# A change to a kernel

A Trainium2 kernel in Tile. Each change is traced through the code before it is run; then its result is given, and at the end why.

## The inputs

From the reference program:

~~~python
D_MODEL = 1024
BATCH = 1
SEQ = 256
DEPTH = 2
RET_HEADS = 4
RET_DK = 64
RET_DV = 128
RET_CHUNK = 128
ROPE_BASE = 10000.0
POOL_GROUPS = 4
POOL_DIM = 128
POOL_WINDOWS = (2, 4, 8, 16)
GDN_HEADS = 4
GDN_DK = 128
GDN_DV = 128
GDN_CONV = 4
GDN_CHUNK = 64
BRANCH_W = 512
N_BRANCH = 3
MOE_GROUPS = 4
MOE_EXPERTS_PER_GROUP = 4
MOE_TOP_K = 2
MOE_HIDDEN = 512
N_EXPERTS = MOE_GROUPS * MOE_EXPERTS_PER_GROUP
DEEPNORM_ALPHA = (2 * DEPTH) ** 0.25
DEEPNORM_BETA = (8 * DEPTH) ** -0.25
LN_EPS = 1e-5
RMS_EPS = 1e-6
IN_SIZES = (RET_HEADS * RET_DK, RET_HEADS * RET_DK, RET_HEADS * RET_DV, RET_HEADS * RET_DV,
            POOL_GROUPS * POOL_DIM,
            GDN_HEADS * GDN_DK, GDN_HEADS * GDN_DK, GDN_HEADS * GDN_DV, GDN_HEADS * GDN_DV,
            GDN_HEADS, GDN_HEADS,
            N_BRANCH * D_MODEL)
IN_COLS = sum(IN_SIZES)
kernel_name = "hybrid_retention_pool_gdn_hiermoe_deepnorm"
~~~

The reference program's inputs, by name, type and shape:

~~~text
x: float32 [1, 256, 1024]
w_in: float32 [2, 1024, 7176]
pool_w: float32 [2, 4, 128, 128]
pool_scale: float32 [2, 512]
conv_w: float32 [2, 4, 1536]
A_log: float32 [2, 4]
dt_bias: float32 [2, 4]
gdn_norm_w: float32 [2, 128]
w_branch: float32 [2, 3, 512, 1024]
w_out: float32 [2, 1024, 1024]
ln1_g: float32 [2, 1024]
ln1_b: float32 [2, 1024]
router_coarse_w: float32 [2, 1024, 4]
router_coarse_b: float32 [2, 4]
router_fine_w: float32 [2, 1024, 16]
router_fine_b: float32 [2, 16]
w_gate: float32 [2, 16, 1024, 512]
w_up: float32 [2, 16, 1024, 512]
w_down: float32 [2, 16, 512, 1024]
ln2_g: float32 [2, 1024]
ln2_b: float32 [2, 1024]
~~~

## The kernel

This version passes the check below. Parts that the changes do not touch are left out, as marked.

~~~python
import math
from contextlib import ExitStack
import numpy as np
import concourse.bass as bass
import concourse.tile as tile
from concourse import mybir
from concourse._compat import with_exitstack
F32 = mybir.dt.float32
F32R = mybir.dt.float32r
I32 = mybir.dt.int32
BF16 = mybir.dt.bfloat16
AF = mybir.ActivationFunctionType
ALU = mybir.AluOpType
AX = mybir.AxisListType
ET = mybir.EngineType
PSUM = bass.MemoryType.PSUM
P = 128
T = 256
D = 1024
DEPTH = 2
ALPHA = (2 * DEPTH) ** 0.25
LN_EPS = 1e-5
RMS_EPS = 1e-6
WINDOWS = (2, 4, 8, 16)
SLOTS = 32
NE = 16
BIG = 1e30
COL = {"rqk": 0, "rv": 512, "rg": 1024, "pu": 1536, "gq": 2048, "gk": 2560, "gv": 3072, "gz": 3584,
       "ba": 4096, "gate": 4104}
GROUPS = (0, 2, 1, 3)
CONST = {}
CONST_W = 0
for _n, _w in (("ident", P), ("sel8", 8), ("selr", 20), ("sel4", 4), ("tri", P), ("ones", P), ("iota", P), ("before", 80),
               ("quad", 4), ("mhalf", 16)):
    CONST[_n] = (CONST_W, _w)
    CONST_W += _w
FIRST_W = CONST["tri"][0]
# ... lines 38 to 45 left out
def make_consts():
    c = np.zeros((P, CONST_W), np.float32)
    def put(name, a):
        o, w = CONST[name]
        c[:, o:o + w] = np.asarray(a, np.float64).reshape(P, w)
# ... lines 51 to 59 left out
    put("ones", np.ones((P, P)))
    put("iota", np.broadcast_to(np.arange(1, P + 1), (P, P)))
    t = np.arange(256)[None, :]
    band = []
# ... lines 64 to 79 left out
    put("sel8", j % 32 == np.arange(8)[None, :])
    put("selr", j % 32 == np.array(list(GROUPS) + [4 + 4 * g + f for g in GROUPS for f in range(4)])[None, :])
    put("sel4", j == 32 * np.arange(4)[None, :])
    return c
@with_exitstack
def trunk(ctx: ExitStack, tc: tile.TileContext, x, w_in, pool_w, pool_scale, conv_w, A_log, dt_bias, gdn_norm_w,
# ... lines 86 to 89 left out
    cpool = ctx.enter_context(tc.tile_pool(name="cpool", bufs=1))
    pool = ctx.enter_context(tc.tile_pool(name="pool", bufs=1))
    pa = ctx.enter_context(tc.tile_pool(name="pa", bufs=4, space=PSUM))
    pt = ctx.enter_context(tc.tile_pool(name="pt", bufs=3, space=PSUM))
    pg_ = ctx.enter_context(tc.tile_pool(name="pg", bufs=1, space=PSUM))
    uid = [0]
    def mk(shape, tag, dt=F32, bufs=1, pool_=None):
        uid[0] += 1
        return (pool_ or pool).tile(shape, dt, tag=tag, name=f"{tag}_{uid[0]}", bufs=bufs)
    def ps_a():
        return mk([P, 512], "a", bufs=4, pool_=pa)
    turn = [0]
    def ps_t():
        turn[0] += 1
        if turn[0] > 0 and turn[0] % 4 == 0:
            return mk([P, 512], "g", bufs=1, pool_=pg_)
        return mk([P, 512], "t", bufs=3, pool_=pt)
    def ps4():
        return ps_t().rearrange("p (h i) -> p h i", h=4)
    def ps2():
        return ps_t().rearrange("p (h i) -> p h i", h=2)
    def page(tag, dt=F32, bufs=1, n=1024):
        return mk([P, n], tag, dt, bufs)
    def h4(t):
        return t.rearrange("p (h i) -> p h i", h=4)
    def bh4(t):
        return t.rearrange("p (b h i) -> p b h i", b=2, h=4)
    def dump(name, ap):
        if name in dbg:
            nc.gpsimd.dma_start(dbg[name], ap)
    def small(tag, shape, dt=F32, bufs=1):
        return mk(shape, "s_" + tag, dt, bufs)
    xt = cpool.tile([P, 2, D], F32, name="xt")
    cst = cpool.tile([P, DENSE_0], F32, name="cst")
    for b in range(2):
        nc.sync.dma_start(xt[:, b, :], x[0, b * P:(b + 1) * P, :])
        if b == 0:
            nc.sync.dma_start(cst[:, 0:FIRST_W], consts[:, 0:FIRST_W])
    R = [mk([P, 2048], f"R{i}") for i in range(5)]
    Mb = [mk([P, 2048], f"M{i}") for i in range(10)]
    T16 = mk([P, 2048], "T16")
    toks = [T16[:, 0:1024], T16[:, 1024:2048]]
    whs, wls = [], []
    def nxt(slots):
        slots.append(slots.pop(0))
        return slots[-1]
    def slots(dt):
        return [mk([P, 2048], n, dt) for n in ("X1", "X2", "W0", "W1")]
    def C(name):
        o, w = CONST[name]
        if o < DENSE_0:
            return cst[:, o:o + w]
        if o < DENSE_1:
            return Mb[8][:, o - DENSE_0:o - DENSE_0 + w]
        return Mb[9][:, o - DENSE_1:o - DENSE_1 + w]
    ident, lt, maskd, tri, ones = C("ident"), C("lt"), C("maskd"), C("tri"), C("ones")
    sel8, selr, sel4 = C("sel8"), C("selr"), C("sel4")
    mlev = C("mlev").rearrange("p (l i) -> p l i", l=6)
    iota = C("iota")
    band0 = C("band")[:, 0:1024].rearrange("p (g t) -> p g t", g=4)
    band1 = C("band")[:, 1024:1536].rearrange("p (g t) -> p g t", g=4)
# ... lines 151 to 153 left out
    chan = cpool.tile([P, 104], F32, name="chan")
    trib = cpool.tile([P, P], BF16, name="trib")
    onesb = cpool.tile([P, P], BF16, name="onesb")
    def load_prep():
        nc.sync.dma_start(cst[:, FIRST_W:], consts[:, FIRST_W:DENSE_0])
        prep = page("zs", bufs=2, n=512)
        nc.sync.dma_start(prep[0:96, 0:P], conv_w.rearrange("l i (c p) -> (l i c) p", p=P))
        nc.sync.dma_start(prep[96:104, 0:P], pool_scale.rearrange("l (g p) -> (l g) p", p=P))
        pch = ps_t()
        nc.vector.tensor_copy(trib, tri)
        nc.vector.tensor_copy(onesb, ones)
        nc.tensor.transpose(pch[:, 0:104], prep[0:104, 0:P], ident[0:104, 0:104])
        nc.vector.tensor_copy(chan, pch[:, 0:104])
    ring = list(R)
    def pieces(src, cond=None):
        r = ring.pop(0)
        ring.append(r)
        views, at = [], 0
        for piece in r if type(r) is tuple else (r,):
            k = piece.shape[1] * src.shape[1] // 2048
            views.append(piece.rearrange("p (a b) -> p a b", a=k))
            if cond is None:
                nc.sync.dma_start(views[-1], src[:, at:at + k, :])
            else:
                nc.sync.dma_start(views[-1], src[:, at:at + k, :], cond=cond)
            at += k
        return views
    def unit(src):
        return pieces(src)[0]
    def rows(ap2):
        return ap2.rearrange("(p k) c -> p k c", p=P)
    def kp(ap2):
        return ap2.rearrange("(k p) c -> p k c", p=P)
    last_pow = [None]
    def rstd_of(src_var, n, eps, tag):
        ve = small(tag + "v", [P, n])
        nc.vector.tensor_scalar_add(ve, src_var, eps)
        r = small(tag, [P, n])
        last_pow[0] = nc.gpsimd.tensor_tensor(r, ve, C("mhalf")[:, 0:n], op=ALU.pow)
        return r
    def layer_norm(b, halves, g_bc, b_bc):
        st = small("lnst", [P, 2, 6], bufs=2)
        mv = small("lnmv", [P, 2], bufs=2)
        for c in range(2):
            nc.vector.bn_stats(st[:, c, :], halves[c])
        nc.vector.bn_aggr(mv, st)
        r = rstd_of(mv[:, 1:2], 1, LN_EPS, "lnr")
        on_dve = (0, 1) if b else (0,)
        if b == 0:
            nmr = small("nmr", [P, 1])
# ... lines 204 to 215 left out
    def bcast(t, src, n):
        nc.gpsimd.dma_start(t[:, 0:n], src.to_broadcast([P, n]))
        return t[:, 0:n]
    def transpose_rows(src, b, evac):
        s = src.rearrange("p (c k) -> p k c", k=8)
        for q in range(2):
            p = ps4()
            for j in range(4):
                nc.tensor.transpose(p[:, j, :], s[:, 4 * q + j, :], ident)
            evac(p, slice(4 * q, 4 * q + 4), slice(b * P, (b + 1) * P))
    def split_evac(hi, lo):
        def f(p, ks, ts_):
            nc.scalar.copy(hi[:, ks, ts_], p)
            nc.vector.tensor_sub(lo[:, ks, ts_], p, hi[:, ks, ts_])
        return f
    def split_w(src, n=None):
        wh = nxt(whs)
        wl = nxt(wls)
        h, lo = (wh, wl) if n is None else (w.rearrange("p (k n) -> p k n", n=n) for w in (wh, wl))
        nc.scalar.copy(h, src)
        nc.vector.tensor_sub(lo, src, h)
        return wh, wl
    def mm3(acc, hi, lo, wh, wl, first, last):
        nc.tensor.matmul(acc, hi, wh, start=first, stop=False)
        nc.tensor.matmul(acc, lo, wh, start=False, stop=False)
        nc.tensor.matmul(acc, hi, wl, start=False, stop=last)
    def mh(t):
        return t[:, None, :].to_broadcast([P, 4, P])
    def flat(v):
        return v.rearrange("p a b -> p (a b)")
    tbs = [slice(0, P), slice(P, T)]
    for l in range(DEPTH):
# ... lines 248 to 253 left out
        def proj(c0):
            acc = [ps_a(), ps_a()]
            for hf in range(2):
                u = unit(rows(w_in[l])[:, 4 * hf:4 * hf + 4, c0:c0 + 512])
                for q in range(2):
                    wh, wl = split_w(flat(u[:, 2 * q:2 * q + 2, :]))
                    for kk in range(2):
                        k = 4 * hf + 2 * q + kk
                        s = slice(kk * 512, kk * 512 + 512)
                        for b in range(2):
                            mm3(acc[b], xh[:, k, tbs[b]], xl[:, k, tbs[b]], wh[:, s], wl[:, s], k == 0, k == 7)
            return acc
# ... lines 266 to 283 left out
                    def w(i):
                        c = l * 48 + i * 12 + ci * 4 + h
                        return chan[:, c:c + 1]
# ... lines 287 to 292 left out
        K = gdn_conv("gk", 1, h4(Mb[0][:, 0:1024]))
        Q = gdn_conv("gq", 0, h4(Mb[0][:, 1024:2048]))
        V = gdn_conv("gv", 2, h4(Mb[5][:, 0:1024]))
        def sm(tag, shape=None):
            return small(tag, shape or [P, 2, 4])
# ... lines 298 to 314 left out
        def bc2(t):
            return t[:, None, :].to_broadcast([P, 2, 4])
# ... lines 317 to 336 left out
        for s, src in ((0, K), (1, Q)):
# ... lines 338 to 360 left out
        U, E = bh4(Mb[1][:, 0:1024]), bh4(Mb[1][:, 1024:2048])
# ... lines 362 to 366 left out
        pg = ps_t()[:, 0:8]
# ... lines 368 to 442 left out
        WT = bh4(Mb[0][:, 0:1024])
        UU = U
# ... lines 445 to 454 left out
        GO = bh4(Mb[5][:, 0:1024])
# ... lines 456 to 496 left out
        def new_y():
            return mk([P, 4, T], "yh", F32R), mk([P, 4, T], "yl", F32R)
        def lift(r, yh, yl):
            first = mixed[0] is None
            if first:
# ... lines 502 to 509 left out
            for half in range(2):
# ... lines 511 to 517 left out
                for b in range(2):
                    if first:
                        nc.vector.tensor_tensor(mixed[b][:, s], acc[b][half], gates[b][:, s], op=ALU.mult)
                    else:
                        nc.vector.tensor_tensor(gates[b][:, s], acc[b][half], gates[b][:, s], op=ALU.mult)
                        (nc.gpsimd if r == 0 else nc.vector).tensor_add(mixed[b][:, s], mixed[b][:, s], gates[b][:, s])
        def transpose_y(src, b, yh, yl):
            p = ps4()
            for h in range(4):
                nc.tensor.transpose(p[:, h, :], src[:, h, :], ident)
            nc.scalar.copy(yh[:, :, tbs[b]], p)
            nc.vector.tensor_sub(yl[:, :, tbs[b]], p, yh[:, :, tbs[b]])
        acc = proj(COL["rqk"])
# ... lines 531 to 533 left out
        acc = proj(COL["rv"])
# ... lines 535 to 576 left out
        acc = proj(COL["rg"])
# ... lines 578 to 586 left out
        acc = proj(COL["pu"])
# ... lines 588 to 593 left out
        yh, yl = new_y()
# ... lines 595 to 614 left out
        yh, yl = new_y()
# ... lines 616 to 618 left out
        acc = proj(COL["gz"])
# ... lines 620 to 627 left out
        yh, yl = new_y()
# ... lines 629 to 638 left out
        acc = [[ps_a(), ps_a()], [ps_a(), ps_a()]]
        for u4 in range(4):
            u = unit(rows(w_out[l])[:, 2 * u4:2 * u4 + 2, :])
            ws = [split_w(u[:, kk, :]) for kk in range(2)]
            order = [(kk, b) for kk in range(2) for b in range(2)] if u4 < 3 else [(kk, b) for b in range(2) for kk in range(2)]
            for kk, b in order:
                k = 2 * u4 + kk
                wh, wl = ws[kk]
                for half in range(2):
                    s = slice(half * 512, half * 512 + 512)
                    mm3(acc[b][half], mxh[:, k, tbs[b]], mxl[:, k, tbs[b]], wh[:, s], wl[:, s], k == 0, k == 7)
        for b in range(2):
            for half in range(2):
                s = slice(half * 512, half * 512 + 512)
                nc.vector.scalar_tensor_tensor(xt[:, b, s], xt[:, b, s], ALPHA, acc[b][half], op0=ALU.mult, op1=ALU.add)
            layer_norm(b, [xt[:, b, 0:512], xt[:, b, 512:1024]], lng, lnb)
        dump(f"x1_{l}", xt)
        acc = [[ps_a(), ps_a()], [ps_a(), ps_a()]]
        aid = small("row", [P, P])
        nc.gpsimd.tensor_scalar_mul(aid, ident, ALPHA)
        def start_acc(b, half, after=None):
            with tc.issue_after(after.ins) if after else ExitStack():
                nc.tensor.matmul(acc[b][half], aid, xt[:, b, half * 512:half * 512 + 512], start=True, stop=False)
        start_acc(0, 0)
        wr = small("wsm", [P, 8, 32])
        nc.vector.memset(wr, 0.0)
        nc.gpsimd.dma_start(wr[:, :, 0:4], rows(rc_w[l]))
        nc.gpsimd.dma_start(wr[:, :, 4:20], rows(rf_w[l]))
        rbn, rb = small("rbn", [P, 20]), small("rb", [P, 20])
        nc.gpsimd.dma_start(rbn[:, 0:4], rc_b[l:l + 1, :].to_broadcast([P, 4]))
        nc.gpsimd.dma_start(rbn[:, 4:20], rf_b[l:l + 1, :].to_broadcast([P, 16]))
        for at, g in enumerate(GROUPS):
            nc.gpsimd.tensor_copy(rb[:, at:at + 1], rbn[:, g:g + 1])
            nc.gpsimd.tensor_copy(rb[:, 4 + 4 * at:8 + 4 * at], rbn[:, 4 + 4 * g:8 + 4 * g])
        X1, X2, W0, W1 = slots(F32)
        xT = X1.rearrange("p (k t) -> p k t", k=8)
        def ev32(p, ks, ts_):
            nc.scalar.copy(xT[:, ks, ts_], p)
        for b in range(2):
            transpose_rows(xt[:, b, :], b, ev32)
        p = ps_t()
        for i in range(2):
            for j in range(4):
                k = 4 * i + j
                nc.tensor.matmul(p[32 * j:32 * j + 32, 0:T], wr[:, k, :], xT[:, k, :],
                                 start=i == 0, stop=i == 1, tile_position=(0, 32 * j))
        part = page("zs", bufs=2, n=512)
        nc.vector.tensor_copy(part[:, 0:T], p[:, 0:T])
        plg = ps_t()[:, 0:40].rearrange("p (b c) -> p b c", b=2)
        for b in range(2):
            routed = nc.tensor.matmul(plg[:, b, :], part[:, tbs[b]], selr, start=True, stop=True)
        lg = small("lg", [P, 2, 20])
        nc.vector.tensor_tensor(lg, plg, rb[:, None, :].to_broadcast([P, 2, 20]), op=ALU.add)
        start_acc(0, 1, routed)
        def b4(t):
            return t[:, :, None].to_broadcast([P, 2, 4])
        lg5 = lg.rearrange("p b (g e) -> p (b g) e", g=5)
        other = lg5[:, :, None, :].to_broadcast([P, 10, 4, 4])
        own = lg5[:, :, :, None].to_broadcast([P, 10, 4, 4])
        ge, gt = (page("ul", bufs=2, n=160).rearrange("p (b x) -> p b x", b=2) for _ in range(2))
        beat = small("beat", [P, 2, 5, 4])
        nc.vector.tensor_tensor(ge.rearrange("p b (g e o) -> p (b g) e o", g=5, e=4), other, own, op=ALU.is_ge)
        nc.vector.tensor_tensor(gt.rearrange("p b (g e o) -> p (b g) e o", g=5, e=4), other, own, op=ALU.is_gt)
        nc.vector.tensor_tensor(ge, ge, C("before")[:, None, :].to_broadcast([P, 2, 80]), op=ALU.mult)
        nc.vector.tensor_tensor(ge, ge, gt, op=ALU.max)
        nc.vector.tensor_reduce(beat.rearrange("p b g e -> p (b g e)"),
                                ge.rearrange("p b (x o) -> p (b x) o", o=4), axis=AX.X, op=ALU.add)
        ohg = small("ohg", [P, 2, 4])
        nc.vector.tensor_scalar(ohg, beat[:, :, 0, :], 0.0, None, op0=ALU.is_equal)
        fine = beat[:, :, 1:5, :]
        og = ohg[:, :, :, None].to_broadcast([P, 2, 4, 4])
        sel = small("sel", [P, 2, 4, 4], BF16)
        for b in range(2):
            nc.vector.scalar_tensor_tensor(sel[:, b].rearrange("p e g -> p g e"), fine[:, b], 1.5, og[:, b],
                                           op0=ALU.is_lt, op1=ALU.mult)
        sel = sel.rearrange("p b e g -> p (b e g)")
        pp = ps_t()[:, 0:48]
        nc.tensor.matmul(pp[:, 0:32], trib, sel, start=True, stop=False)
        nc.tensor.matmul(pp[:, 16:32], onesb, sel[:, 0:16], start=False, stop=True)
        nc.tensor.matmul(pp[:, 32:48], onesb, sel[:, 0:16], start=True, stop=False)
        counted = nc.tensor.matmul(pp[:, 32:48], onesb, sel[:, 16:32], start=False, stop=True)
        start_acc(1, 0, counted)
        pos = small("pos", [P, 2, 16])
        nc.vector.scalar_tensor_tensor(pos.rearrange("p b e -> p (b e)"), pp[:, 0:32], 1.0, sel, op0=ALU.add, op1=ALU.mult)
        G2 = page("t2", bufs=2, n=512).rearrange("p (i b e s) -> p i b e s", i=2, b=2, e=4)
        gT2 = mk([P, 2, T], "t2", F32R, 2)
        def quad_slots(q):
            G = G2[:, q % 2]
            if q == 0:
                for b in range(2):
                    nc.vector.tensor_tensor(G[:, b], pos[:, b, 0:4, None].to_broadcast([P, 4, SLOTS]),
                                            iota[:, None, 0:SLOTS].to_broadcast([P, 4, SLOTS]), op=ALU.is_equal)
            else:
                for b in range(2):
                    for e in range(4):
                        nc.gpsimd.tensor_scalar(G[:, b, e, :], iota[:, 0:SLOTS], pos[:, b, 4 * q + e:4 * q + e + 1], None,
                                                op0=ALU.is_equal)
            return [G[:, b].rearrange("p e s -> p (e s)") for b in range(2)]
        xks = [xt[:, b, :].rearrange("p (c k) -> p k c", k=8) for b in range(2)]
        xgs = [X1[:, 1024 * i:1024 * i + 1024].rearrange("p (k s) -> p k s", k=8) for i in range(2)]
        def gather(dst, picks, ks, turns, at=None):
            at = ks[0] if at is None else at
            p = ps_t()
            width = dst.shape[2]
            view = p[:, 0:len(ks) * width].rearrange("p (k s) -> p k s", s=width)
            for i, k in enumerate(ks):
                for b in range(2):
                    done = nc.tensor.matmul(view[:, i, :], xks[b][:, k, :], picks[b], start=b == 0, stop=b == 1)
            if turns % 2:
                nc.vector.tensor_copy(dst[:, at:at + len(ks), :], view)
            else:
                nc.scalar.copy(dst[:, at:at + len(ks), :], view)
            return done
        Gq = quad_slots(0)
        cnt = small("cnt", [P, 16], I32)
        nc.vector.tensor_copy(cnt, pp[:, 32:48])
        for i in range(4):
            done = gather(xgs[0], Gq, [2 * i, 2 * i + 1], i)
        start_acc(1, 1, done)
        scratch = page("zs", bufs=2, n=512)[:, 0:128]
        oh1, oh2, dif = (scratch[:, 32 * i:32 * i + 32].rearrange("p (b g e) -> p b g e", b=2, g=4)
                         for i in range(3))
        mx, ce, pg = small("mx", [P, 2]), small("ce", [P, 2, 4]), small("pg", [P, 2])
        e2, w1 = small("e2", [P, 2]), small("w1", [P, 2])
        for b in range(2):
            nc.vector.scalar_tensor_tensor(oh1[:, b], fine[:, b], 0.0, og[:, b], op0=ALU.is_equal, op1=ALU.mult)
            nc.vector.scalar_tensor_tensor(oh2[:, b], fine[:, b], 1.0, og[:, b], op0=ALU.is_equal, op1=ALU.mult)
        nc.vector.tensor_reduce(mx, lg[:, :, 0:4], axis=AX.X, op=ALU.max)
        nc.vector.tensor_sub(dif, oh2, oh1)
        nc.vector.tensor_sub(ce, lg[:, :, 0:4], b4(mx))
        nc.vector.tensor_mul(dif, dif, lg[:, :, 4:20].rearrange("p b (g e) -> p b g e", g=4))
        nc.scalar.activation(ce, ce, AF.Exp)
        nc.vector.tensor_reduce(e2, dif.rearrange("p b g e -> p b (g e)"), axis=AX.X, op=ALU.add)
        nc.vector.tensor_reduce(pg, ce, axis=AX.X, op=ALU.add)
        nc.scalar.activation(e2, e2, AF.Exp)
        ahead = small("brk", [P, 2])
        nc.scalar.activation(ahead, e2, AF.Silu)
        nc.vector.reciprocal(pg, pg)
        nc.vector.tensor_scalar_add(w1, e2, 1.0)
        nc.vector.reciprocal(w1, w1)
        nc.vector.tensor_mul(w1, w1, pg)
        nc.vector.tensor_mul(e2, e2, w1)
        comb = small("comb", [P, 2, 4, 4])
        for b in range(2):
            nc.vector.tensor_scalar_mul(oh1[:, b], oh1[:, b], w1[:, b:b + 1])
        for b in range(2):
            nc.vector.scalar_tensor_tensor(comb[:, b].rearrange("p e g -> p g e"), oh2[:, b], e2[:, b:b + 1], oh1[:, b],
                                           op0=ALU.mult, op1=ALU.add)
        comb = comb.rearrange("p b e g -> p b (e g)")
        dump(f"comb{l}", comb)
        spv = nc.values_load_multi_w_load_instructions(cnt[0:1, :], engines=[ET.SP], min_val=0, max_val=T)[1]
        dense_ring = list(ring)
        halves = (page("mix0"), mk([P, 1024], "W2"))
        ring[:] = [Mb[i] for i in (0, 1, 2, 3, 4, 8, 7, 9, 6, 5)] + ring + [halves, W0, W1, X2, T16]
        held = len(ring)
        units = []
        def expert_unit(i):
            e, j = divmod(i, 6)
            we_ = GROUPS[e % 4] * 4 + e // 4
            if j < 4:
                src = rows((w_up if j % 2 else w_gate)[l, we_])[:, 4 * (j // 2):4 * (j // 2) + 4, :]
            else:
                src = kp(w_down[l, we_])[:, 2 * (j - 4):2 * (j - 4) + 2, :]
            units.append([v[:, k, :] for v in pieces(src, spv[e] > 0 if i >= held else None) for k in range(v.shape[1])])
        def fetch(upto):
            while len(units) < min(upto, 6 * NE):
                expert_unit(len(units))
        hh, hoT = (page("ul", bufs=2, n=512) for _ in range(2))
        y = page("yh")
        gg = small("wsm", [P, 2, P])
        nc.gpsimd.memset(hh, 0.0)
        nc.gpsimd.memset(y, 0.0)
        gu = mk([P, 512], "g", bufs=1, pool_=pg_)
        turn[0] = -100000
        def weigh(hi, lo, src, w):
            nc.scalar.activation(hi, src, AF.Identity, scale=w)
            nc.vector.scalar_tensor_tensor(lo, src, w, hi, op0=ALU.mult, op1=ALU.subtract)
        def picks(eng, e, base):
            for b in range(2):
                eng.tensor_scalar(gg[:, b, :], iota, float(base), pos[:, b, e:e + 1], op0=ALU.add, op1=ALU.is_equal)
        def slot_turn(e, n):
            goT = mk([P, 512], "zs", F32R, 2)[:, 0:T]
            wo = small("wo", [P, 1])
            p = ps_t()
            for j in range(P // n):
                out = p[n * j:n * j + n]
                for b in range(2):
                    nc.tensor.matmul(out[:, tbs[b]], gg[:, b, 0:n], ident, start=True, stop=True, tile_position=(0, n * j))
                for b in range(2):
                    nc.tensor.matmul(out[:, T:T + 1], gg[:, b, 0:n], comb[:, b, e:e + 1], start=b == 0, stop=b == 1,
                                     tile_position=(0, n * j))
            nc.vector.tensor_copy(goT, p[:, 0:T])
            nc.vector.tensor_copy(wo, p[:, T:T + 1])
            return goT, wo
        def gathered(n):
            xo = []
            for i in range(2):
                xo.append(page("zs", bufs=2, n=512)[:, 0:4 * n].rearrange("p (k s) -> p k s", k=4))
                gather(xo[i], [gg[:, b, 0:n] for b in range(2)], list(range(4 * i, 4 * i + 4)), i, 0)
            return [xo[k // 4][:, k % 4, :] for k in range(8)]
        def overflow_64(e, light=False):
            u = units[6 * e:6 * e + 6]
            xo = gathered(64)
            p = ps_t()
            for k in range(8):
                for j in range(2):
                    nc.tensor.matmul(p[64 * j:64 * j + 64, :], xo[k], u[j + 2 * (k // 4)][k % 4],
                                     start=k == 0, stop=k == 7, tile_position=(0, 64 * j))
            ho = page("yl", n=512)
            nc.scalar.activation(ho[64:128, :], p[0:64, :], AF.Silu)
            nc.vector.tensor_mul(ho[64:128, :], ho[64:128, :], p[64:128, :])
            goT, wo = slot_turn(e, 64)
            p = ps_t()
            for k in range(4):
                nc.tensor.transpose(p[:, 64 * k:64 * k + 64], ho[64:128, k * P:(k + 1) * P], ident[64:128, 64:128])
            nc.scalar.copy(hoT[:, 0:T], p[:, 0:T])
            p = ps_t()
            for k in range(4):
                for j in range(2):
                    nc.tensor.matmul(p[64 * j:64 * j + 64, :], hoT[:, 64 * k:64 * k + 64], u[4 + k // 2][k % 2][:, 512 * j:512 * j + 512],
                                     start=k == 0, stop=k == 3, tile_position=(0, 64 * j))
            yo = mk([P, 2, 512], "mix1", F32R)
            weigh(yo[:, 0, :], yo[:, 1, :], p, wo)
            for i in range(2):
                for b in range(2):
                    for j in range(2):
                        r = slice(64 * j, 64 * j + 64)
                        nc.tensor.matmul(acc[b][j], goT[r, tbs[b]], yo[r, i, :], start=False, stop=False)
        def overflow_128(e):
            u = units[6 * e:6 * e + 6]
            xo = gathered(P)
            pr = ps_t(), ps_t()
            for j, p in enumerate(pr):
                for k in range(8):
                    nc.tensor.matmul(p, xo[k], u[j + 2 * (k // 4)][k % 4], start=k == 0, stop=k == 7)
            ho = page("yl", n=512)
            nc.scalar.activation(ho, pr[0], AF.Silu)
            nc.vector.tensor_mul(ho, ho, pr[1])
            goT, wo = slot_turn(e, P)
            p = ps4()
            for k in range(4):
                nc.tensor.transpose(p[:, k, :], ho[:, k * P:(k + 1) * P], ident)
            nc.scalar.copy(h4(hoT), p)
            hi, lo = mk([P, D], "mix1", F32R), mk([P, D], "yl", F32R)
            for half in range(2):
                s = slice(half * 512, half * 512 + 512)
                p = ps_t()
                for k in range(4):
                    nc.tensor.matmul(p, hoT[:, k * P:k * P + P], u[4 + k // 2][k % 2][:, s], start=k == 0, stop=k == 3)
                weigh(hi[:, s], lo[:, s], p, wo)
                for yy in (hi, lo):
                    for b in range(2):
                        nc.tensor.matmul(acc[b][half], goT[:, tbs[b]], yy[:, s], start=False, stop=False)
        def gate_up(e):
            xg = xgs[e // 4 % 2]
            es = slice(e % 4 * SLOTS, (e % 4 + 1) * SLOTS)
            p = gu
            for k in range(8):
                for j in range(4):
                    c = (j % 2) * 256
                    nc.tensor.matmul(p[32 * j:32 * j + 32, 0:256], xg[:, k, es],
                                     units[6 * e + j // 2 + 2 * (k // 4)][k % 4][:, c:c + 256], start=k == 0, stop=k == 7,
                                     tile_position=(0, 32 * j))
            nc.scalar.activation(hh[64:128, 0:256], p[0:64, 0:256], AF.Silu)
            nc.vector.tensor_mul(hh[64:128, 256:512], hh[64:128, 0:256], p[64:128, 0:256])
        def turned(e):
            p = ps_t()[:, 0:128].rearrange("p (c s) -> p c s", c=2)
            for c in range(2):
                nc.tensor.transpose(p[:, c, :], hh[64:128, 256 + c * P:256 + (c + 1) * P], ident[64:128, 64:128])
            hT = small("hT", [P, 2, 2, SLOTS])
            nc.vector.tensor_copy(hT, p.rearrange("p c (f s) -> p f c s", f=2))
            return hT
        def down(e, hT):
            p = ps_t()
            for k in range(4):
                for j in range(4):
                    nc.tensor.matmul(p[32 * j:32 * j + 32, 0:256], hT[:, k // 2, k % 2, :],
                                     units[6 * e + 4 + k // 2][k % 2][:, 256 * j:256 * j + 256], start=k == 0, stop=k == 3,
                                     tile_position=(0, 32 * j))
            ys = slice(32 * (e % 4), 32 * (e % 4) + 32)
            for j in range(4):
                dst, src = y[ys, 256 * j:256 * j + 256], p[32 * j:32 * j + 32, 0:256]
                if j % 2:
                    nc.vector.tensor_copy(dst, src)
                else:
                    nc.scalar.copy(dst, src)
        def slot_rows(G, q):
            p = ps_t()
            for b in range(2):
                nc.tensor.transpose(p[:, tbs[b]], G[b], ident)
            for b in range(2):
                nc.tensor.matmul(p[:, T:T + 4], G[b], comb[:, b, 4 * q:4 * q + 4], start=b == 0, stop=b == 1)
            gT = gT2[:, q % 2]
            nc.scalar.copy(gT, p[:, 0:T])
            wq, w4 = small(("mx", "pg")[q % 2], [P, 1]), small("ce", [P, 4])
            nc.vector.tensor_tensor(w4, p[:, T:T + 4], C("quad"), op=ALU.mult)
            nc.vector.tensor_reduce(wq, w4, axis=AX.X, op=ALU.add)
            return gT, wq
        def scatter(gT, wq, last=False):
            hi, lo = mk([P, D], "mix1", F32R), mk([P, D], "yl", F32R)
            for half in range(2):
                s = slice(half * 512, half * 512 + 512)
                weigh(hi[:, s], lo[:, s], y[:, s], wq)
                for i, yy in enumerate((hi, lo)):
                    for b in range(2):
                        nc.tensor.matmul(acc[b][half], gT[:, tbs[b]], yy[:, s], start=False, stop=last and i == 1)
        fetch(held)
        rowsq = {}
        Gs = {0: Gq}
        picks(nc.gpsimd, 0, SLOTS)
        def count(e):
            return nc.values_load(cnt[0:1, e:e + 1], engines=[ET.PE, ET.DVE, ET.Activation], min_val=0, max_val=T,
                                  skip_runtime_bounds_check_because="a count of tokens, at most T")
        n, hT = count(0), None
        for e in range(NE):
            q = e // 4
            def finish():
                if e:
                    down(e - 1, turned(e - 1))
            with tc.If(n > 0) as some:
                with tc.If(n > SLOTS) as more:
                    with tc.If(n > SLOTS + 64) as most:
                        finish()
                        overflow_128(e)
                        gate_up(e)
                    with most.Else():
                        finish()
                        overflow_64(e)
                        gate_up(e)
                    with tc.If(n > SLOTS + P):
                        picks(nc.vector, e, SLOTS + P)
                        overflow_64(e)
                        with tc.If(n > SLOTS + P + 64):
                            picks(nc.vector, e, SLOTS + P + 64)
                            overflow_64(e)
                with more.Else():
                    finish()
                    gate_up(e)
            if e:
                with some.Else():
                    finish()
            fetch(6 * e + 4 + held)
            if e + 1 < NE:
                n = count(e + 1)
                picks(nc.gpsimd, e + 1, SLOTS)
            if q < 3:
                if e % 4 == 0:
                    Gs[q + 1] = quad_slots(q + 1)
                gather(xgs[(q + 1) % 2], Gs[q + 1], [2 * (e % 4), 2 * (e % 4) + 1], e)
            if e % 4 == 2:
                rowsq[q] = slot_rows(Gs[q], q)
            if e % 4 == 0 and q:
                scatter(*rowsq[q - 1])
        down(NE - 1, turned(NE - 1))
        scatter(*rowsq[3], True)
        turn[0] = 0
        gb = ring[0]
        ring[:] = [r for r in ring if any(r is x_ for x_ in R)]
        lng, lnb = gb[:, 0:1024], gb[:, 1024:2048]
        nc.sync.dma_start(lng, ln2_g[l:l + 1, :].to_broadcast([P, D]))
        nc.sync.dma_start(lnb, ln2_b[l:l + 1, :].to_broadcast([P, D]))
        for b in range(2):
            layer_norm(b, acc[b], lng, lnb)
        dump(f"x2_{l}", xt)
    for b in range(2):
        nc.sync.dma_start(out[0, b * P:(b + 1) * P, :], xt[:, b, :])
_INS = ["x", "w_in", "pool_w", "pool_scale", "conv_w", "A_log", "dt_bias", "gdn_norm_w", "w_branch", "w_out",
        "ln1_g", "ln1_b", "router_coarse_w", "router_coarse_b", "router_fine_w", "router_fine_b",
        "w_gate", "w_up", "w_down", "ln2_g", "ln2_b"]
_OUTS = [((1, T, D), "float32")]
def kernel(**inputs):
    import concourse.bacc as _bacc
    from concourse.bass_utils import run_bass_kernel_spmd as _run
    nc = _bacc.Bacc("TRN2", target_bir_lowering=False, num_devices=1)
    arrays, args = {}, []
    inputs = dict(inputs, consts=make_consts())
    for name in _INS + ["consts"]:
        a = np.ascontiguousarray(inputs[name])
        arrays[f"in_{name}_dram"] = a
        args.append(nc.dram_tensor(f"in_{name}_dram", a.shape, mybir.dt.from_np(a.dtype), kind="ExternalInput").ap())
    for i, (shape, dtype) in enumerate(_OUTS):
        dt = mybir.dt.from_np(np.dtype(dtype))
        args.append(nc.dram_tensor(f"out_{i}_dram", shape, dt, kind="ExternalOutput").ap())
    with tile.TileContext(nc) as tc:
        trunk(tc, *args)
    r = _run(nc, [arrays], core_ids=[0])
    return r.results[0]["out_0_dram"]
~~~

## The check

Each version is built for the chip and then run in the instruction-level simulator with its race detector on. The run must end, and the outputs must be finite and agree with the reference within bounds. A version can fail by a data race, a semaphore race, a deadlock, NaN or inf, wrong values, a read of memory that it has not written, or a refusal by the build. The simulator fills memory that was never written with NaN and refuses most reads of bytes that still belong to an earlier tile. Tile gives a tile its slot at its first write; tiles of one tag take their slots in the order in which the code first writes them, while other ready work may be reordered; a deadlock over slots is found when the kernel is built.

## Change 1, to the kernel above

~~~diff
--- before.py
+++ after.py
@@ -101,7 +101,7 @@
     turn = [0]
     def ps_t():
         turn[0] += 1
-        if turn[0] > 0 and turn[0] % 4 == 0:
+        if turn[0] % 4 == 0:
             return mk([P, 512], "g", bufs=1, pool_=pg_)
         return mk([P, 512], "t", bufs=3, pool_=pt)
     def ps4():
@@ -736,9 +736,8 @@
             return [G[:, b].rearrange("p e s -> p (e s)") for b in range(2)]
         xks = [xt[:, b, :].rearrange("p (c k) -> p k c", k=8) for b in range(2)]
         xgs = [X1[:, 1024 * i:1024 * i + 1024].rearrange("p (k s) -> p k s", k=8) for i in range(2)]
-        def gather(dst, picks, ks, turns, at=None):
+        def gather(dst, picks, ks, turns, p, at=None):
             at = ks[0] if at is None else at
-            p = ps_t()
             width = dst.shape[2]
             view = p[:, 0:len(ks) * width].rearrange("p (k s) -> p k s", s=width)
             for i, k in enumerate(ks):
@@ -752,9 +751,8 @@
         Gq = quad_slots(0)
         cnt = small("cnt", [P, 16], I32)
         nc.vector.tensor_copy(cnt, pp[:, 32:48])
-        for i in range(4):
-            done = gather(xgs[0], Gq, [2 * i, 2 * i + 1], i)
-        start_acc(1, 1, done)
+        for i in range(2):
+            done = gather(xgs[0], Gq, [2 * i, 2 * i + 1], i, ps_t())
         scratch = page("zs", bufs=2, n=512)[:, 0:128]
         oh1, oh2, dif = (scratch[:, 32 * i:32 * i + 32].rearrange("p (b g e) -> p b g e", b=2, g=4)
                          for i in range(3))
@@ -808,18 +806,19 @@
         gg = small("wsm", [P, 2, P])
         nc.gpsimd.memset(hh, 0.0)
         nc.gpsimd.memset(y, 0.0)
-        gu = mk([P, 512], "g", bufs=1, pool_=pg_)
-        turn[0] = -100000
+        turn[0] = 0
+        gu_0, bank_t, bank_c, gu_1 = (ps_t() for _ in range(4))
+        gus = [gu_1, gu_0]
         def weigh(hi, lo, src, w):
             nc.scalar.activation(hi, src, AF.Identity, scale=w)
             nc.vector.scalar_tensor_tensor(lo, src, w, hi, op0=ALU.mult, op1=ALU.subtract)
         def picks(eng, e, base):
             for b in range(2):
-                eng.tensor_scalar(gg[:, b, :], iota, float(base), pos[:, b, e:e + 1], op0=ALU.add, op1=ALU.is_equal)
-        def slot_turn(e, n):
+                last = eng.tensor_scalar(gg[:, b, :], iota, float(base), pos[:, b, e:e + 1], op0=ALU.add, op1=ALU.is_equal)
+            return last
+        def slot_turn(e, n, p):
             goT = mk([P, 512], "zs", F32R, 2)[:, 0:T]
             wo = small("wo", [P, 1])
-            p = ps_t()
             for j in range(P // n):
                 out = p[n * j:n * j + n]
                 for b in range(2):
@@ -830,16 +829,19 @@
             nc.vector.tensor_copy(goT, p[:, 0:T])
             nc.vector.tensor_copy(wo, p[:, T:T + 1])
             return goT, wo
-        def gathered(n):
+        def gathered(e, n):
             xo = []
             for i in range(2):
                 xo.append(page("zs", bufs=2, n=512)[:, 0:4 * n].rearrange("p (k s) -> p k s", k=4))
-                gather(xo[i], [gg[:, b, 0:n] for b in range(2)], list(range(4 * i, 4 * i + 4)), i, 0)
+                gather(xo[i], [gg[:, b, 0:n] for b in range(2)], list(range(4 * i, 4 * i + 4)), i,
+                       gus[e % 2] if i else bank_t, 0)
             return [xo[k // 4][:, k % 4, :] for k in range(8)]
-        def overflow_64(e, light=False):
+        def overflow_64(e, between=None):
             u = units[6 * e:6 * e + 6]
-            xo = gathered(64)
-            p = ps_t()
+            xo = gathered(e, 64)
+            if between:
+                between()
+            p = bank_t
             for k in range(8):
                 for j in range(2):
                     nc.tensor.matmul(p[64 * j:64 * j + 64, :], xo[k], u[j + 2 * (k // 4)][k % 4],
@@ -847,12 +849,12 @@
             ho = page("yl", n=512)
             nc.scalar.activation(ho[64:128, :], p[0:64, :], AF.Silu)
             nc.vector.tensor_mul(ho[64:128, :], ho[64:128, :], p[64:128, :])
-            goT, wo = slot_turn(e, 64)
-            p = ps_t()
+            goT, wo = slot_turn(e, 64, gus[e % 2])
+            p = bank_t
             for k in range(4):
                 nc.tensor.transpose(p[:, 64 * k:64 * k + 64], ho[64:128, k * P:(k + 1) * P], ident[64:128, 64:128])
             nc.scalar.copy(hoT[:, 0:T], p[:, 0:T])
-            p = ps_t()
+            p = bank_t
             for k in range(4):
                 for j in range(2):
                     nc.tensor.matmul(p[64 * j:64 * j + 64, :], hoT[:, 64 * k:64 * k + 64], u[4 + k // 2][k % 2][:, 512 * j:512 * j + 512],
@@ -864,36 +866,41 @@
                     for j in range(2):
                         r = slice(64 * j, 64 * j + 64)
                         nc.tensor.matmul(acc[b][j], goT[r, tbs[b]], yo[r, i, :], start=False, stop=False)
-        def overflow_128(e):
+        def overflow_128(e, between):
             u = units[6 * e:6 * e + 6]
-            xo = gathered(P)
-            pr = ps_t(), ps_t()
+            xo = gathered(e, P)
+            between()
+            pr = gus[e % 2], bank_t
             for j, p in enumerate(pr):
                 for k in range(8):
                     nc.tensor.matmul(p, xo[k], u[j + 2 * (k // 4)][k % 4], start=k == 0, stop=k == 7)
             ho = page("yl", n=512)
             nc.scalar.activation(ho, pr[0], AF.Silu)
             nc.vector.tensor_mul(ho, ho, pr[1])
-            goT, wo = slot_turn(e, P)
-            p = ps4()
+            goT, wo = slot_turn(e, P, gus[e % 2])
+            p = h4(bank_t)
             for k in range(4):
                 nc.tensor.transpose(p[:, k, :], ho[:, k * P:(k + 1) * P], ident)
             nc.scalar.copy(h4(hoT), p)
             hi, lo = mk([P, D], "mix1", F32R), mk([P, D], "yl", F32R)
             for half in range(2):
                 s = slice(half * 512, half * 512 + 512)
-                p = ps_t()
+                p = bank_t if half else gus[e % 2]
                 for k in range(4):
                     nc.tensor.matmul(p, hoT[:, k * P:k * P + P], u[4 + k // 2][k % 2][:, s], start=k == 0, stop=k == 3)
                 weigh(hi[:, s], lo[:, s], p, wo)
                 for yy in (hi, lo):
                     for b in range(2):
                         nc.tensor.matmul(acc[b][half], goT[:, tbs[b]], yy[:, s], start=False, stop=False)
-        def gate_up(e):
+        def gate_up(e, first=False):
             xg = xgs[e // 4 % 2]
             es = slice(e % 4 * SLOTS, (e % 4 + 1) * SLOTS)
-            p = gu
+            p, hT = gus[e % 2], None
             for k in range(8):
+                if k == 4 and first:
+                    extras(e)
+                    if e:
+                        hT = turned(e - 1)
                 for j in range(4):
                     c = (j % 2) * 256
                     nc.tensor.matmul(p[32 * j:32 * j + 32, 0:256], xg[:, k, es],
@@ -901,15 +908,16 @@
                                      tile_position=(0, 32 * j))
             nc.scalar.activation(hh[64:128, 0:256], p[0:64, 0:256], AF.Silu)
             nc.vector.tensor_mul(hh[64:128, 256:512], hh[64:128, 0:256], p[64:128, 0:256])
+            return hT
         def turned(e):
-            p = ps_t()[:, 0:128].rearrange("p (c s) -> p c s", c=2)
+            p = bank_t[:, 0:128].rearrange("p (c s) -> p c s", c=2)
             for c in range(2):
                 nc.tensor.transpose(p[:, c, :], hh[64:128, 256 + c * P:256 + (c + 1) * P], ident[64:128, 64:128])
             hT = small("hT", [P, 2, 2, SLOTS])
             nc.vector.tensor_copy(hT, p.rearrange("p c (f s) -> p f c s", f=2))
             return hT
         def down(e, hT):
-            p = ps_t()
+            p = bank_t
             for k in range(4):
                 for j in range(4):
                     nc.tensor.matmul(p[32 * j:32 * j + 32, 0:256], hT[:, k // 2, k % 2, :],
@@ -918,33 +926,44 @@
             ys = slice(32 * (e % 4), 32 * (e % 4) + 32)
             for j in range(4):
                 dst, src = y[ys, 256 * j:256 * j + 256], p[32 * j:32 * j + 32, 0:256]
-                if j % 2:
-                    nc.vector.tensor_copy(dst, src)
-                else:
-                    nc.scalar.copy(dst, src)
+                nc.scalar.copy(dst, src)
         def slot_rows(G, q):
-            p = ps_t()
+            p = bank_c
             for b in range(2):
                 nc.tensor.transpose(p[:, tbs[b]], G[b], ident)
             for b in range(2):
                 nc.tensor.matmul(p[:, T:T + 4], G[b], comb[:, b, 4 * q:4 * q + 4], start=b == 0, stop=b == 1)
-            gT = gT2[:, q % 2]
-            nc.scalar.copy(gT, p[:, 0:T])
-            wq, w4 = small(("mx", "pg")[q % 2], [P, 1]), small("ce", [P, 4])
+            nc.scalar.copy(gT2[:, q % 2], p[:, 0:T])
             nc.vector.tensor_tensor(w4, p[:, T:T + 4], C("quad"), op=ALU.mult)
-            nc.vector.tensor_reduce(wq, w4, axis=AX.X, op=ALU.add)
-            return gT, wq
-        def scatter(gT, wq, last=False):
+            nc.vector.tensor_reduce(wqs[q % 2], w4, axis=AX.X, op=ALU.add)
+        def weighed(q):
             hi, lo = mk([P, D], "mix1", F32R), mk([P, D], "yl", F32R)
             for half in range(2):
                 s = slice(half * 512, half * 512 + 512)
-                weigh(hi[:, s], lo[:, s], y[:, s], wq)
-                for i, yy in enumerate((hi, lo)):
+                weigh(hi[:, s], lo[:, s], y[:, s], wqs[q % 2])
+            return hi, lo
+        def scatter(q, hl, last=False):
+            for half in range(2):
+                s = slice(half * 512, half * 512 + 512)
+                for i, yy in enumerate(hl):
                     for b in range(2):
-                        nc.tensor.matmul(acc[b][half], gT[:, tbs[b]], yy[:, s], start=False, stop=last and i == 1)
+                        nc.tensor.matmul(acc[b][half], gT2[:, q % 2, tbs[b]], yy[:, s], start=False, stop=last and i == 1)
+        def extras(e):
+            q = e // 4
+            if e == 0:
+                gather(xgs[0], Gq, [4, 5], 0, bank_t)
+                gather(xgs[0], Gq, [6, 7], 1, gus[1])
+                nc.tensor.matmul(acc[1][1], aid, xt[:, 1, 512:1024], start=True, stop=False)
+            if q < 3:
+                gather(xgs[(q + 1) % 2], Gs[q + 1], [2 * (e % 4), 2 * (e % 4) + 1], e, bank_c)
+            if e % 4 == 2:
+                slot_rows(Gs[q], q)
+            if e % 4 == 1 and q:
+                scatter(q - 1, rows_y[q - 1])
+        wqs, w4 = (small("mx", [P, 1]), small("pg", [P, 1])), small("ce", [P, 4])
         fetch(held)
-        rowsq = {}
-        Gs = {0: Gq}
+        rows_y = {}
+        Gs = {0: Gq, 1: quad_slots(1)}
         picks(nc.gpsimd, 0, SLOTS)
         def count(e):
             return nc.values_load(cnt[0:1, e:e + 1], engines=[ET.PE, ET.DVE, ET.Activation], min_val=0, max_val=T,
@@ -955,15 +974,14 @@
             def finish():
                 if e:
                     down(e - 1, turned(e - 1))
+                extras(e)
             with tc.If(n > 0) as some:
                 with tc.If(n > SLOTS) as more:
                     with tc.If(n > SLOTS + 64) as most:
-                        finish()
-                        overflow_128(e)
+                        overflow_128(e, finish)
                         gate_up(e)
                     with most.Else():
-                        finish()
-                        overflow_64(e)
+                        overflow_64(e, finish)
                         gate_up(e)
                     with tc.If(n > SLOTS + P):
                         picks(nc.vector, e, SLOTS + P)
@@ -972,26 +990,22 @@
                             picks(nc.vector, e, SLOTS + P + 64)
                             overflow_64(e)
                 with more.Else():
-                    finish()
-                    gate_up(e)
-            if e:
-                with some.Else():
-                    finish()
+                    hT = gate_up(e, True)
+                    if e:
+                        down(e - 1, hT)
+            with some.Else():
+                finish()
             fetch(6 * e + 4 + held)
             if e + 1 < NE:
                 n = count(e + 1)
-                picks(nc.gpsimd, e + 1, SLOTS)
-            if q < 3:
-                if e % 4 == 0:
-                    Gs[q + 1] = quad_slots(q + 1)
-                gather(xgs[(q + 1) % 2], Gs[q + 1], [2 * (e % 4), 2 * (e % 4) + 1], e)
-            if e % 4 == 2:
-                rowsq[q] = slot_rows(Gs[q], q)
+                picked = picks(nc.gpsimd, e + 1, SLOTS)
+            if e % 4 == 3 and q < 2:
+                with tc.issue_after(picked.ins):
+                    Gs[q + 2] = quad_slots(q + 2)
             if e % 4 == 0 and q:
-                scatter(*rowsq[q - 1])
+                rows_y[q - 1] = weighed(q - 1)
         down(NE - 1, turned(NE - 1))
-        scatter(*rowsq[3], True)
-        turn[0] = 0
+        scatter(3, weighed(3), True)
         gb = ring[0]
         ring[:] = [r for r in ring if any(r is x_ for x_ in R)]
         lng, lnb = gb[:, 0:1024], gb[:, 1024:2048]
~~~

### Trace

1. Hunks in order.
- `ps_t` drops the `turn[0] > 0` test: tags "g" (1 slot) and "t" (3 slots).
- `gather` takes its bank `p` as an argument.
- The gathers before the loop fall from 4 to 2, and `start_acc(1, 1, done)` is removed: `xgs[0]` k 4..7, `acc[1][1]`.
- `gu` is replaced by long-lived banks `gu_0`, `bank_t`, `bank_c`, `gu_1`; `picks` returns its last instruction; `slot_turn` takes a bank.
- `gathered`, `overflow_64` and `overflow_128` use fixed banks and call `between()` after the gathers.
- `gate_up` alternates `gus[e % 2]`; with `first` it runs `extras(e)` and `turned(e - 1)` at k == 4.
- `turned` and `down` use `bank_t`; `down` copies on ScalarE only; `slot_rows` uses `bank_c`, `wqs`, `w4`.
- `scatter` splits into `weighed` (tags "mix1", "yl") and `scatter`; `extras` is new; `Gs[1]` is built before the loop.
- Loop: `finish` calls `extras`; `some.Else` exists for e = 0; `quad_slots(q + 2)` at e % 4 == 3; `weighed(q - 1)` at e % 4 == 0.

2. PSUM slots. `turn[0] = 0`, then four `ps_t()` calls give turn 1, 2, 3 (tag "t": `gu_0`, `bank_t`, `bank_c`) and turn 4 (tag "g": `gu_1`). That is three tiles for three "t" slots and one for the "g" slot. Are earlier tiles still held? `pp` is last read by `nc.vector.tensor_copy(cnt, pp[:, 32:48])`, and the two pre-loop gather banks by their evacuation copies, all before the loop. No `ps_t()` call is left inside the loop. With the four "a" banks the total is 8. `turn[0]` is never negative now, so the dropped test changes nothing.

3. Is `xgs[0]` complete when expert 0 reads it? The pre-loop gathers fill k 0..3. In `more.Else`, `gate_up(0, True)` reads k 0..3 into `gus[0]` = `gu_1`. At k == 4 `extras(0)` gathers [4, 5] through `bank_t`, [6, 7] through `gus[1]` = `gu_0`, and `xgs[1]` [0, 1] through `bank_c`. None of these is `gu_1`, so the open group keeps its written-bits. In the overflow branches `finish` runs before `gate_up(e)`, and k 4..7 are written by then.

4. `acc[1][1]` is now started by `nc.tensor.matmul(acc[1][1], aid, xt[:, 1, 512:1024], start=True, stop=False)` in `extras(0)`. The four paths `most`, `most.Else`, `more.Else` and `some.Else` each run `extras(0)` once. In the overflow paths `between()` precedes the `start=False` matmuls onto `acc`. The later `overflow_64(e)` calls pass no `between`, so the start is not repeated.

5. `hh` and `y`. `turned(e - 1)` at k == 4 reads `hh[64:128, 256:512]` before the Silu and `tensor_mul` of expert e rewrite it. `down(e - 1, hT)` follows and fills `y[32 * ((e-1) % 4) ...]`. For q = 1, `down(3)` runs in trip 4, `weighed(0)` reads `y` at the end of trip 4, and `down(4)` overwrites `y[0:32]` in trip 5. After the loop `down(15)` precedes `weighed(3)`. The values reach their readers in the right order.

6. `G2`, `gT2`, `wqs`.
- `Gs[0]` (half 0) is last read by `slot_rows` at e = 2 and rewritten as `Gs[2]` at the end of e = 3, then first read at e = 4.
- `Gs[1]` is read at e = 0..3 and 6, and rewritten as `Gs[3]` at the end of e = 7.
- `gT2[:, 0]` is written at e = 2, read at e = 5, rewritten at e = 10; `gT2[:, 1]` at 6, 9, 14, with the last read after the loop.
- `wqs[0]` is written at e = 2 and 10 and read at the ends of e = 4 and 12; `wqs[1]` is written at 6 and 14 and read at the end of 8 and after the loop.
Every branch writes them through `extras`. The earlier "mx", "pg" and "ce" tiles end in the router arithmetic. `extras` uses TensorE, VectorE and ScalarE, the three engines for which `count` loads `n`; the GpSimd `quad_slots` calls stay outside the `If`.

7. Reuse of `bank_t`. In `overflow_64` the sequence is gather, evacuation, `turned`, copy, `down`, copies, gate/up matmuls, Silu and mul, transposes, `nc.scalar.copy(hoT[:, 0:T], ...)`, down matmuls, `weigh`. Each new TensorE write has a read by another engine on the same tile before it, so Tile makes it wait; this includes the row-64 transposes against the full-array matmuls. Each gate/up and down group opens with `start=k == 0`, each gather group with `start=b == 0`. The Trainium skill, page "PSUM — Partial Sum Buffer", states that the first flag clears bits over the bank but not data, and no two groups here are open in one bank and quadrant. `overflow_128` alternates `gus[e % 2]` and `bank_t` in the same way.

8. Lifetime of `hi` and `lo`. `weighed` makes `hi, lo = mk([P, D], "mix1", F32R), mk([P, D], "yl", F32R)`, with `mk`'s default `bufs=1`. For q = 1 they are written at the end of trip 4, outside any `If`, so they take the only "mix1" slot and the only "yl" slot. In the passing version the same pair was written and consumed within one `scatter` call between two `If` blocks. Now the readers are in trip 5: `if e % 4 == 1 and q: scatter(q - 1, rows_y[q - 1])`. That line is traced four times, in `most`, `most.Else`, `more.Else` and `some.Else`.

9. Does anything in trip 5 need those slots before the last reader? In `most`, `overflow_128(5, finish)` runs `between()`, then `ho = page("yl", n=512)` and writes it with `nc.scalar.activation(ho, pr[0], AF.Silu)`. That first write needs the "yl" slot. `lo` is released only after all its accessors, and three sets of them lie in branches traced after `most`, inside the same `tc.If(n > 0)` and its `Else`. The `most` block is scheduled as one unit and cannot finish without the slot, while the release cannot come until the later branches are placed. The same holds for `hi, lo = mk([P, D], "mix1", ...)` further on in `overflow_128`, and for `ho` and `yo` in `overflow_64`. At run time only one branch executes, but slots are assigned at build over all traced branches, whatever the counts. No printed line gives "yl" or "mix1" a second slot. The cycle recurs at e = 9 and e = 13.

10. Remaining places. `picked` is defined at e = 3 and 7, where it is used. Tags "zs" (2 slots), "hT" and "wo" have all their accessors within one branch. `layer_norm` and `lift` are partly left out and do not decide this. No SBUF tag or shape grows.

11. Weighing. Steps 2 to 7 close on printed lines, and the data flow is right on each single path. Steps 8 and 9 give a slot wait that does not depend on inputs or schedule: a one-slot tag is held by an outer tile with readers in later branches, and a tile inside an earlier branch asks for it. It would be met at build, at trip e = 5 of layer 0, before any simulation. The forecast is a deadlock over the "yl" slot. A pass would need the release to be placed per branch, which no printed line provides.

Verdict before the run: it deadlocks (chance of passing: 20 in 100).

### Result

The version deadlocked.

~~~text
DeadlockException: Deadlock detected!
Tile yl_435_5292 (needed by I-5293, InstActivation from kernel.py::878) is waiting for a slot of tag 'yl' of pool 'pool' (bufs=1); all of that tag's slots are held by yl_431_5211.
If the tiles on a line above must be live at the same time, raise bufs= for their tag or give some of them another tag.
  line 1036, in kernel: with tile.TileContext(nc) as tc:
~~~

## Trying a fix

Step 9 found it: `yl_431_5211` is `weighed(0)`'s `lo`; `yl_435_5292` is `ho` in `overflow_128(5, finish)`, first written by I-5293 at line 878. A repair must confine `hi` and `lo` to each branch of trip 5, before `down(4)` rewrites `y[0:32]`; "mix1" needs it too.

~~~diff
--- before.py
+++ after.py
@@ -951,4 +951,5 @@
         def extras(e):
             q = e // 4
+            hl = weighed(q - 1) if e % 4 == 1 and q else None
             if e == 0:
                 gather(xgs[0], Gq, [4, 5], 0, bank_t)
@@ -959,9 +960,8 @@
             if e % 4 == 2:
                 slot_rows(Gs[q], q)
-            if e % 4 == 1 and q:
-                scatter(q - 1, rows_y[q - 1])
+            if hl:
+                scatter(q - 1, hl)
         wqs, w4 = (small("mx", [P, 1]), small("pg", [P, 1])), small("ce", [P, 4])
         fetch(held)
-        rows_y = {}
         Gs = {0: Gq, 1: quad_slots(1)}
         picks(nc.gpsimd, 0, SLOTS)
@@ -973,7 +973,7 @@
             q = e // 4
             def finish():
+                extras(e)
                 if e:
                     down(e - 1, turned(e - 1))
-                extras(e)
             with tc.If(n > 0) as some:
                 with tc.If(n > SLOTS) as more:
@@ -1003,6 +1003,4 @@
                 with tc.issue_after(picked.ins):
                     Gs[q + 2] = quad_slots(q + 2)
-            if e % 4 == 0 and q:
-                rows_y[q - 1] = weighed(q - 1)
         down(NE - 1, turned(NE - 1))
         scatter(3, weighed(3), True)
~~~

Each branch now makes, reads and releases its own "mix1" and "yl" pair inside `extras`, ahead of any `ho` or `yo`. `finish` runs `extras` before `down`, so all four paths weigh `y` before its first 32 rows change. No tile grows. The remaining risk is a second fault hidden so far: banks, `gT2`, `wqs` and `w4` are first written inside an `If` and shared by its branches. The build got past their first writes, which favours a pass. Chance of passing: 80 in 100.

The patched version passed the check.

The pass confirms that a pair allocated, read and released within each branch closes the slot deadlock; the patched version was not run on a chip. The patch cures the fault for the check. It gives up weighing between the two `If` blocks and, in `finish`, puts `extras` before `down`. The same edit serves trips 9 and 13 and the "mix1" tag; no run tested "mix1" alone.

Two sentences of the try were too wide. Confining the pair to each branch is one repair, not the only one: the message also names more slots, if they fit, or another tag. The build had also not got past every first write: `wqs[1]` is first written by `slot_rows` in trip 6, after the write in trip 5 at which the build stopped. The patched run covers it.

## Why change 1 failed

The rule comes from the code and the message: `mk` defaults to `bufs=1`, and a tile that is written before a `tc.If` and read inside it keeps its tag's one slot until that `If` ends. A first write of that tag inside a branch then waits for a slot that is released only after the `If`, which cannot finish without that write. Before the change `scatter` wrote and read its pair in one call between two `If` blocks, so no such tile was live across a branch.

On a chip. The build stops while the instructions are being ordered, so no program exists and nothing reaches a chip.

The trace in hindsight. The forecast was right, and steps 8 and 9 decided it. The message bears out step 11: for a tile written before the `If`, release is not placed per branch. The second wait that step 9 names, on "mix1", was not reported and was not run on its own; the patched version removes it in the same way.

To carry over. When a tile written before a `tc.If` has readers in any of its branches, find all tiles of the same tag that are first written in that `tc.If`, ahead of the last traced reader or behind it. The outer tile and as many of them as are live at one time must fit in `bufs`; tiles that are released in turn can share one slot.
